# A change to a kernel

A Trainium2 kernel in raw Bass. Each change is traced through the code before it is run; then its result is given, and at the end why.

## The inputs

From the reference program:

~~~python
D_MODEL = 1024
BATCH = 1
SEQ = 256
DEPTH = 1
MEM_LEN = 256
EPS = 1e-6
SSD_HEADS = 16
SSD_HEAD_DIM = 64
SSD_WIDTH = SSD_HEADS * SSD_HEAD_DIM
SSD_GROUPS = 4
SSD_STATE = 128
CONV_WIDTH = 4
SSD_CHUNK = 128
CONV_CH = SSD_WIDTH + 2 * SSD_GROUPS * SSD_STATE
DA_HEADS = 8
DA_HEAD_DIM = 64
DA_V_DIM = 2 * DA_HEAD_DIM
DA_WIDTH = DA_HEADS * DA_V_DIM
Q_BLOCK = 128
NUM_BUCKETS = 32
MAX_DISTANCE = 128
IN_SIZES = (SSD_WIDTH, CONV_CH, SSD_HEADS, DA_WIDTH, DA_WIDTH, DA_WIDTH)
IN_WIDTH = SSD_WIDTH + CONV_CH + SSD_HEADS + 3 * DA_WIDTH
MIX_WIDTH = SSD_WIDTH + DA_WIDTH
CROSS_HEADS = 4
CROSS_HEAD_DIM = D_MODEL // CROSS_HEADS
D_FF = 2816
DEPTH_2 = 2
N_MIXERS = 4
N_MEM = 256
NEG = -1e30
D_FF_2 = ((8 * D_MODEL // 3 + 255) // 256) * 256
POOL_WINDOWS = (2, 4, 8, 16)
POOL_GROUP = D_MODEL // len(POOL_WINDOWS)
NSA_HEADS = 16
NSA_KV_HEADS = 4
NSA_HEAD_DIM = D_MODEL // NSA_HEADS
NSA_CMP_BLOCK = 32
NSA_CMP_STRIDE = 16
NSA_SEL_BLOCK = 64
NSA_N_SELECT = 16
def setup_inputs(seed=0):
    out = dict(first_inputs(seed))
    for name, value in second_inputs(seed + 1).items():
        if name != "x":
            out[name + "_2"] = value
    return out
def setup_inputs(seed=0):
    import zlib
    import numpy as np
    out = dict(_drawn_inputs(seed))
    spreads = {}
    factors = {'norm_ffn1_w': 4.556,
     'conv_b': 6.933,
     'd_skip': 6.235,
     'ssd_norm_w': 4.716,
     'lambda_k1': 3.31,
     'lambda_k2': 2.981,
     'subln_w': 6.307,
     'norm_cross_w': 8.0,
     'norm_mem_w': 8.0,
     'norm_ffn2_w': 8.0,
     'ffn1_norm_2': 5.314,
     'mix_norm_2': 3.936,
     'xattn_norm_2': 8.0,
     'mem_norm_2': 8.0,
     'ffn2_norm_2': 6.51,
     'pool_b_2': 3.233,
     'nsa_cmp_pos_2': 2.759,
     'final_norm_2': 2.806}
    for name, (base, spread) in spreads.items():
        noise = np.random.default_rng([zlib.crc32(name.encode()), seed]).standard_normal(out[name].shape)
        drawn = base * np.exp(spread * noise) if base else spread * noise
        out[name] = __import__('jax').numpy.asarray(drawn.astype(out[name].dtype))
    for name, factor in factors.items():
        out[name] = (out[name] * factor).astype(out[name].dtype)
    return out
~~~

## The kernel

This version passes the check below. Parts that the changes do not touch are left out, as marked.

~~~python
from contextlib import ExitStack
import math
import numpy as np
import concourse.bass as bass
from concourse import mybir
F32 = mybir.dt.float32
F32R = mybir.dt.float32r
BF16 = mybir.dt.bfloat16
ALU = mybir.AluOpType
ACT = mybir.ActivationFunctionType
AX_X = mybir.AxisListType.X
P = 128
S = 256
# ... lines 14 to 44 left out
DOUBLE = 4
COLS = {}
def _cols():
    at = 0
# ... lines 49 to 57 left out
K_IDENT, K_TRIU, K_SEGMASK, K_CAUSAL, K_CMPMASK, K_ANYVIS, K_ONES, K_LATER, K_PAIR, K_INVCNT, NCONST = 0, 128, 256, 384, 640, 672, 674, 802, 930, 932, 996
# ... lines 59 to 74 left out
class Position:
    def __init__(self):
# ... lines 77 to 81 left out
        self.stat = 0
# ... lines 83 to 90 left out
def program(nc, weights, cols, consts, rows, dtw, w2c, relb, onehot, x_in, mems, out, toep):
# ... lines 92 to 94 left out
    with ctx:
        def sb(name, shape, dt=F32):
            return ctx.enter_context(nc.sbuf_tensor(name, shape, dt))
        def sem(name):
            return ctx.enter_context(nc.semaphore(name))
        raw = sb("raw", [P, RAW, 2048])
        w_hi = sb("w_hi", [P, SPL, 2048], F32R)
        w_lo = sb("w_lo", [P, SPL, 2048], F32R)
        x = sb("x", [P, KC, S])
        xT = sb("xT", [P, KC, 2, S], F32R)
        xT_hi, xT_lo = xT[:, :, 0, :], xT[:, :, 1, :]
        mT = sb("mT", [P, KC, 2, S], F32R)
# ... lines 107 to 120 stand in the diff
        minus_half = sb("minus_half", [P, 16])
        small = sb("small", [P, 512])
        dtw_hi = sb("dtw_hi", [P, KC, 64], F32R)
        dtw_lo = sb("dtw_lo", [P, KC, 64], F32R)
        arena_at = -(-nc.sbuf_base // 32) * 32
        arena = sb("arena", [P, ARENA])
        more_hidden = nc.alloc_sbuf_tensor_at("more_hidden", [P, KF - 12, 2, S], F32R, offset=arena_at + 4 * A_HIDDEN)
        PS = ctx.enter_context(nc.psum_tensor("PS", [P, 8, 512], F32))
# ... lines 129 to 141 left out
        rcol, var, var2 = (stat[:, i:i + 2] for i in (0, 4, 6))
        r1, r2 = stat[:, 8:10], stat[:, 10:12]
        mcols, mvar = stat[:, 12:16], stat[:, 16:20]
# ... lines 145 to 148 left out
        ident = con[:, K_IDENT:K_IDENT + P]
# ... lines 150 to 171 left out
        def heads(v, n, w):
            return v.unsqueeze(2).broadcast_to([P, n, w])
# ... lines 174 to 204 left out
        mhi_ready = sem("mhi_ready")
        mlo_ready = sem("mlo_ready")
        sq_ready = sem("sq_ready")
        sq2_ready = sem("sq2_ready")
        pool_step = sem("pool_step")
        acc_ready = sem("acc_ready")
# ... lines 211 to 217 stand in the diff
        scaled = sem("scaled")
        normed = sem("normed")
        bank_free = [sem(f"bank_free{i}") for i in range(4)]
        gain_ready = sem("gain_ready")
        msq_ready = sem("msq_ready")
        macc_ready = sem("macc_ready")
# ... lines 224 to 230 stand in the diff
        x_logits = sem("x_logits")
        x_max = sem("x_max")
        x_exp = sem("x_exp")
        x_prob = sem("x_prob")
        x_turned = sem("x_turned")
        x_probT = sem("x_probT")
# ... lines 237 to 349 left out
        def _(sp):
# ... lines 351 to 354 left out
            sp.dma_start(con[:], consts).then_inc(setup, 16)
# ... lines 356 to 371 left out
        def _(pool):
# ... lines 373 to 381 left out
            def chain(instruction):
                steps[0] += 1
                instruction.then_inc(pool_step, 1)
                pool.wait_ge(pool_step, steps[0])
# ... lines 386 to 393 left out
            def statistic(dst, double=False, chunks=KC):
                n = at.stat
                for c in range(1, chunks):
                    pool.wait_ge(sq_ready, KC * n + c + 1)
                    last = pool.tensor_tensor(acc[:, 0, :], sq[:, 0, :] if c == 1 else acc[:, 0, :], sq[:, c, :], ALU.add)
                    if double:
                        chain(last)
                        pool.wait_ge(sq2_ready, c + 1)
                        last = pool.tensor_tensor(acc[:, 1, :], sq2[:, 0, :] if c == 1 else acc[:, 1, :], sq2[:, c, :],
# ... lines 403 to 407 left out
                if not double:
# ... lines 409 to 416 left out
                at.stat += 1
            def memory_statistics():
# ... lines 419 to 421 left out
                for i in range(2):
# ... lines 423 to 426 left out
                    pool.tensor_tensor(acc[:, i, :], v[:, 0, :], v[:, 1, :], ALU.add).then_inc(macc_ready, 1)
                pool.wait_ge(mvar_ready, 1)
                pool.tensor_tensor(mcols, mvar, minus_half[:, 0:4], ALU.pow).then_inc(mcol_ready, 1)
# ... lines 430 to 432 left out
            for i, stage in enumerate(STAGES):
# ... lines 434 to 442 left out
                if stage == "mixer":
# ... lines 444 to 446 left out
                    pool.wait_ge(rrow_ready, at.stat)
                    pool.dma_start(both[:], bass.AP(tensor=toep.tensor, offset=0, ap=[[1, P], [384, 4], [1, S]])
# ... lines 449 to 452 left out
                    pool.dma_start(area(A_BIAS, 4, S),
                                   bass.AP(tensor=toep.tensor, offset=4 * 384, ap=[[1, P], [384, 4], [1, S]])
# ... lines 455 to 468 left out
        def _(pe):
            at = Position()
            def mm3(out, lh, ll, rh, rl, start, stop):
                pe.matmul(out, lh, rh, start=start, stop=False, skip_group_check=True)
                pe.matmul(out, lh, rl, start=False, stop=False, skip_group_check=True)
                return pe.matmul(out, ll, rh, start=False, stop=stop, skip_group_check=True)
# ... lines 475 to 487 left out
            def statistic_sums(double=False, bank=0):
                pe.wait_ge(acc_ready, at.stat + 1)
                for j in range(4 if double else 2):
                    last = pe.matmul(PS[:, bank, j:j + 1], acc[:, j // 2, (j % 2) * P:(j % 2 + 1) * P],
                                     con[:, K_ONES:K_ONES + 1], start=True, stop=True, skip_group_check=True)
                last.then_inc(sum_done, 1)
            def square_sums(bank, order):
                for c in order:
                    if c is None:
                        pe.wait_ge(acc_ready, at.stat + 1)
                    else:
                        pe.wait_ge(sq_ready, KC * at.stat + c + 1)
                    v = acc[:, 0, :] if c is None else sq[:, c, :]
                    for j in range(2):
# ... lines 502 to 513 stand in the diff
                split_done = xlo_ready if src == "x" else mlo_ready
                pe.wait_ge(lo_ready, n + 1)
                for part, first in ((0, 0), (0, 4), (1, 0), (1, 4)) if fresh is None else ((0, 0), (1, 0), (0, 4), (1, 4)):
                    for k in range(first, first + 4):
                        if fresh is not None and part == 0:
                            pe.wait_ge(split_done, fresh * KC + k + 1)
                        o = PS[:, bank, part * 256:(part + 1) * 256]
# ... lines 521 to 548 left out
            def ffn():
                n0, f0 = at.tile, at.ffn
                double = at.norm - 1 == DOUBLE
                def paired(n, slot, bank, fresh=None, mid=None, halves=False, mid_at=(0, 4)):
                    if halves and fresh is not None:
                        for first in (0, 4):
                            pe.wait_ge(lo_ready if first else first_lo, n + 1)
                            for part in range(2):
                                for k in range(first, first + 4):
                                    pe.wait_ge(xhi_ready, k + 1)
                                    w = k * 256 + part * P
                                    pe.matmul(PS[:, bank + part, 0:S], w_hi[:, slot, w:w + P], xT_hi[:, k, :],
                                              start=k == 0, stop=False, skip_group_check=True)
                                    pe.matmul(PS[:, bank + part, 0:S], w_lo[:, slot, w:w + P], xT_hi[:, k, :],
                                              start=False, stop=k == KC - 1, skip_group_check=True)
                            for part in range(2):
                                for k in range(first, first + 4):
                                    pe.wait_ge(xlo_ready, k + 1)
                                    w = k * 256 + part * P
                                    last = pe.matmul(PS[:, bank + part, S:2 * S], w_hi[:, slot, w:w + P], xT_lo[:, k, :],
                                                     start=False, stop=k == KC - 1, skip_group_check=True)
# ... lines 570 to 573 left out
                    for part, first in ((0, 0), (0, 4), (1, 0), (1, 4)) if fresh is None else ((0, 0), (1, 0), (0, 4), (1, 4)):
                        for k in range(first, first + 4):
# ... lines 576 to 580 left out
                            pe.matmul(PS[:, bank + part, :], w_hi[:, slot, w:w + P],
                                      xT[:, k].rearrange("p a b -> p (a b)"), start=k == 0, stop=False,
                                      skip_group_check=True)
                            last = pe.matmul(PS[:, bank + part, 0:S], w_lo[:, slot, w:w + P], xT_hi[:, k, :],
                                             start=False, stop=k == KC - 1, skip_group_check=True)
# ... lines 586 to 591 left out
                if f0 and not double:
# ... lines 593 to 597 left out
                elif not double:
                    statistic_row()
                for i in range(1, FI):
                    first, second = None, None
                    if i == 1 and double:
# ... lines 603 to 608 left out
                    gate_up(2 * i + 1, second, (0, 0))
                at.norm += 1
                def memory_sums():
                    pe.wait_ge(macc_ready, 2)
                    pe.wait_ge(up_taken, FI)
                    for j in range(4):
                        last = pe.matmul(PS[:, 7, j:j + 1], acc[:, j // 2, (j % 2) * P:(j % 2 + 1) * P],
# ... lines 616 to 626 stand in the diff
                    for k in range(KF):
                        m, c = divmod(d * KF + k, 16)
                        n = n0 + 2 * FI + m
                        if c == 0:
                            pe.wait_ge(lo_ready, n + 1)
                        if d == 0 and k % 2 == 0:
                            pe.wait_ge(hlo_ready, f0 + k // 2 + 1)
                        right = hidden_part(k // 2)[:, k % 2]
                        pe.matmul(PS[:, d % 4, :], w_hi[:, n % SPL, c * P:(c + 1) * P], right.rearrange("p a b -> p (a b)"),
                                  start=k == 0, stop=False, skip_group_check=True)
                        last = pe.matmul(PS[:, d % 4, 0:S], w_lo[:, n % SPL, c * P:(c + 1) * P], right[:, 0, :],
                                         start=False, stop=k == KF - 1, skip_group_check=True)
# ... lines 639 to 650 left out
            def cross():
# ... lines 652 to 659 left out
                def logits(h, b):
                    evacuated(f"q{h}")
                    evacuated(f"k{h}")
                    for t in range(TT):
                        for c in range(2):
                            last = pe.matmul(PS[:, b, t * S:(t + 1) * S], q[:, 2 * h + c, t * P:(t + 1) * P],
                                             k[:, 2 * h + c, :], start=c == 0, stop=c == 1, skip_group_check=True)
                    last.then_inc(x_logits, 1)
                def turn_probs(h, b):
                    pe.wait_ge(x_prob, h0 + h + 1)
                    for t in range(TT):
                        for m in range(TT):
                            last = pe.transpose(PS[:, b, m * S + t * P:m * S + (t + 1) * P],
                                                s[:, h % 2, t, m * P:(m + 1) * P], ident)
                    last.then_inc(x_turned, 1)
                def weigh(h, b):
                    evacuated(f"v{h}")
                    pe.wait_ge(x_probT, h0 + h + 1)
                    for c in range(2):
                        at0 = h * X_DIM + c * P
                        for m in range(TT):
                            last = pe.matmul(PS[:, b, c * S:(c + 1) * S], v[:, m, at0:at0 + P], wT[:, h % 2, m, :],
                                             start=m == 0, stop=m == 1, skip_group_check=True)
# ... lines 683 to 692 left out
                pe.wait_ge(rrow_ready, at.stat)
# ... lines 694 to 729 left out
            def pool_cross():
# ... lines 731 to 750 left out
                def logits(h, b):
                    evacuated(f"q{h}")
                    evacuated(f"k{h}")
                    for t in range(TT):
                        for c in range(2):
                            last = pe.matmul(PS[:, b, t * S:(t + 1) * S], q[:, 2 * h + c, t * P:(t + 1) * P],
                                             k[:, 2 * h + c, :], start=c == 0, stop=c == 1, skip_group_check=True)
                    last.then_inc(x_logits, 1)
                def turn_probs(h, b):
                    pe.wait_ge(x_prob, h0 + h + 1)
                    for t in range(TT):
                        for m in range(TT):
                            last = pe.transpose(PS[:, b, m * S + t * P:m * S + (t + 1) * P],
                                                s[:, h % 2, t, m * P:(m + 1) * P], ident)
                    last.then_inc(x_turned, 1)
                def weigh(h, b):
                    evacuated(f"v{h}")
                    pe.wait_ge(x_probT, h0 + h + 1)
                    for c in range(2):
                        at0 = h * X_DIM + c * P
                        for m in range(TT):
                            last = pe.matmul(PS[:, b, c * S:(c + 1) * S], v[:, m, at0:at0 + P], wT[:, h % 2, m, :],
                                             start=m == 0, stop=m == 1, skip_group_check=True)
# ... lines 774 to 781 left out
                pe.wait_ge(rrow_ready, at.stat)
# ... lines 783 to 792 left out
                pe.wait_ge(rrow_ready, at.stat)
# ... lines 794 to 826 left out
            def mixer():
# ... lines 828 to 831 left out
                def turn_xs(j):
# ... lines 833 to 836 left out
                    for m in range(TT):
                        for c in range(2):
                            last = pe.transpose(PS[:, j % 2, m * 256 + c * P:m * 256 + (c + 1) * P],
                                                xsT[:, j % 2, c, m * P:(m + 1) * P], ident)
                    last.then_inc(xs_turned, 1)
                def segment(i):
                    if i >= 2:
                        pe.wait_ge(y_taken, i - 1)
                    pe.matmul(PS[:, i % 2, :], ident16[:], mask16[:].unsqueeze(1).broadcast_to([P, 4, P]),
                              start=True, stop=False, skip_group_check=True)
                    pe.wait_ge(lb_ready, i + 1)
                    pe.matmul(PS[:, i % 2, :], con[:, K_LATER:K_LATER + P], lb[:, i % 2].rearrange("p a b -> p (a b)"),
                              start=False, stop=True, skip_group_check=True).then_inc(seg_done, 1)
                def couple(i):
# ... lines 851 to 853 left out
                    pe.matmul(PS[:, 2 + m, 0:P], bT[:, g, m * P:(m + 1) * P], cT[:, g, m * P:(m + 1) * P],
                              start=True, stop=True, skip_group_check=True).then_inc(cb_done, 1)
                def scan(i):
                    g, m = i // 2, i % 2
                    pe.wait_ge(m_ready, i + 1)
                    for r in range(4):
                        h = 4 * g + r
                        last = pe.matmul(PS[:, m, r * 64:(r + 1) * 64], seg[:, m, r, :],
                                         xdt[:, m, h * 64:(h + 1) * 64], start=True, stop=True, skip_group_check=True)
                    if m == 1:
                        last = pe.matmul(PS[:, m, 256:512], cT[:, g, P:2 * P], prevT[:, g, :],
                                         start=True, stop=True, skip_group_check=True)
                    last.then_inc(y_done, 1)
                def turn_y(g, b):
                    pe.wait_ge(y_scaled, g + 1)
                    for c in range(2):
                        for m in range(TT):
                            last = pe.transpose(PS[:, b, c * 256 + m * P:c * 256 + (m + 1) * P],
                                                xn[:, m, (2 * g + c) * P:(2 * g + c + 1) * P], ident)
                    last.then_inc(y_turned, 1)
                def logits(h, b):
# ... lines 875 to 880 left out
                    for c in range(2):
                        f = slice(64 * c, 64 * c + 64)
                        pe.matmul(PS[:, b + c, 0:P], q[f, e, 0:P], k[f, e, 0:P], start=True, stop=True,
                                  skip_group_check=True)
                        last = pe.matmul(PS[:, b + c, P:3 * P], q[f, e, P:2 * P], k[f, e, :], start=True, stop=True,
                                         skip_group_check=True)
                    last.then_inc(logits_done, 1)
                def turn_probs(h, b):
# ... lines 889 to 891 left out
                    for k in range(3):
                        last = pe.transpose(PS[:, b, k * P:(k + 1) * P], ds[:, h % 2, 0, k * P:(k + 1) * P], ident)
                    last.then_inc(prob_turned, 1)
                def weigh(h, b, taken_o=None):
# ... lines 896 to 902 left out
                    pe.matmul(PS[:, b, 0:P], w[:, 0:P], v[:, 0, f], start=True, stop=True, skip_group_check=True)
                    pe.matmul(PS[:, b, P:2 * P], w[:, P:2 * P], v[:, 0, f], start=True, stop=False,
                              skip_group_check=True)
                    pe.matmul(PS[:, b, P:2 * P], w[:, 2 * P:3 * P], v[:, 1, f], start=False, stop=True,
                              skip_group_check=True).then_inc(pv_done, 1)
                def turn_o(h, b):
                    pe.wait_ge(o_scaled, h + 1)
                    for t in range(TT):
                        last = pe.transpose(PS[:, b, 256 + t * P:256 + (t + 1) * P], do[:, h % 2, t, :], ident)
# ... lines 912 to 924 left out
                pe.wait_ge(rrow_ready, at.stat)
# ... lines 926 to 934 left out
                for m in range(TT):
                    last = pe.transpose(PS[:, 3, 256 + m * 16:256 + (m + 1) * 16],
                                        area(A_DTT, S)[0:16, m * P:(m + 1) * P], ident[0:16, 0:16])
# ... lines 938 to 940 left out
                triu, ones = con[:, K_TRIU:K_TRIU + P], con[:, K_ONES:K_ONES + P]
                next_proj("x", False)
                pe.wait_ge(la_ready, 1)
                pe.matmul(PS[:, 3, 32:64], triu, la, start=True, stop=True, skip_group_check=True)
                pe.matmul(PS[:, 3, 64:80], ones, la[:, 0:16], start=True, stop=True,
                          skip_group_check=True).then_inc(lc_done, 1)
# ... lines 947 to 959 left out
                for g in range(4):
                    last = pe.transpose(PS[:, 2, g * P:(g + 1) * P], bT[:, g, 0:P], ident)
# ... lines 962 to 967 left out
                for g in range(4):
                    last = pe.matmul(PS[:, 2 + g // 2, (g % 2) * 256:(g % 2 + 1) * 256], btok[:, g, :], xdte[:, g, :],
                                     start=True, stop=True, skip_group_check=True)
# ... lines 971 to 1050 left out
            def nsa():
# ... lines 1052 to 1083 left out
                pe.wait_ge(rrow_ready, at.stat)
# ... lines 1085 to 1139 left out
                def logits(i):
# ... lines 1141 to 1144 left out
                    for a in range(2):
                        o = PS[:, 2 - 2 * (i % 2) + a, :].rearrange("p (b s) -> p b s", b=2)
                        pe.matmul(o[:, :, 0:nk], q[64 * a:64 * a + 64, c, t * P:(t + 1) * P],
                                  kk[64 * a:64 * a + 64, c // 2, :, 0:nk], start=True, stop=False,
                                  skip_group_check=True)
                    for a in range(2):
                        o = PS[:, 2 - 2 * (i % 2) + a, :].rearrange("p (b s) -> p b s", b=2)
                        last = pe.matmul(o[:, :, t * P:(t + 1) * P], ident16[:],
                                         mask16[:].unsqueeze(1).broadcast_to([P, 2, P]), start=False, stop=True,
                                         skip_group_check=True)
# ... lines 1155 to 1230 left out
        def _(act):
# ... lines 1232 to 1292 left out
            def statistic_row(dst, double=False, bank=1):
                act.wait_ge(row_done, at.stat + 1)
# ... lines 1295 to 1300 left out
            def ffn():
# ... lines 1302 to 1317 left out
                double = at.norm - 1 == DOUBLE
# ... lines 1319 to 1354 left out
                if f0 == 0:
                    act.wait_ge(mrow_done, 1)
# ... lines 1357 to 1372 left out
            def evacuate(out, func=ACT.Copy, scale=rcol, split_next=True):
                act.wait_ge(rcol_ready, at.stat)
# ... lines 1375 to 1726 left out
            def nsa():
# ... lines 1728 to 1737 left out
                def gelu(i):
                    act.wait_ge(hid_turned, i + 1)
                    for c in range(2):
# ... lines 1741 to 1743 left out
                        else:
                            o = area(A_HIDC + 128 + c * 256, NSA_KV, 4, 16)[:, :, :, 0:NCMP]
                            v = v.unsqueeze(2).broadcast_to([P, NSA_KV, 4, NCMP])
# ... lines 1747 to 1781 left out
                for a in range(2):
                    last = act.activation(vbd[:, :, 64 * a:64 * a + 64],
                                          PS[:, 2, 0:128].rearrange("p (u d) -> p u d", u=2), ACT.Copy,
                                          scale=con[:, K_PAIR + a:K_PAIR + a + 1])
# ... lines 1786 to 1848 left out
        def _(dve):
            at = Position()
            steps = [0]
            def chain(instruction):
                steps[0] += 1
                instruction.then_inc(dve_step, 1)
                dve.wait_ge(dve_step, steps[0])
            def split(n, slot, raw_slot):
                dve.wait_ge(hi_ready, n + 1)
                dve.tensor_tensor(w_lo[:, slot, :], raw[:, raw_slot, :], w_hi[:, slot, :],
                                  ALU.subtract).then_inc(lo_ready, 1)
# ... lines 1860 to 1873 left out
            def low_part(c, src, name, hi, lo, hi_done, lo_done, n):
                dve.wait_ge(hi_done, KC * n + c + 1)
                dve.scalar_tensor_tensor(lo[:, c, :], src[:, c, :], column(name, c), hi[:, c, :],
                                         ALU.mult, ALU.subtract).then_inc(lo_done, 1)
            def first_presplit():
                dve.wait_ge(first_hi, 1)
                dve.tensor_tensor(w_lo[:, 0, 0:1024], raw[:, 0, 0:1024], w_hi[:, 0, 0:1024],
                                  ALU.subtract).then_inc(first_lo, 1)
                dve.wait_ge(setup_gain, 16)
                dve.wait_ge(setup_x, 16)
                for c in range(KC):
                    low_part(c, x, "ffn0", xT_hi, xT_lo, xhi_ready, xlo_ready, 0)
                    if c == 3:
                        dve.wait_ge(hi_ready, 1)
                        dve.wait_ge(first_lo, 1)
                        dve.tensor_tensor(w_lo[:, 0, 1024:2048], raw[:, 0, 1024:2048], w_hi[:, 0, 1024:2048],
                                          ALU.subtract).then_inc(lo_ready, 1)
                dve.wait_ge(first_hi, 2)
                dve.tensor_tensor(w_lo[:, 1, 0:1024], raw[:, 1, 0:1024], w_hi[:, 1, 0:1024],
                                  ALU.subtract).then_inc(first_lo, 1)
                dve.wait_ge(hi_ready, 2)
                dve.wait_ge(first_lo, 2)
                dve.tensor_tensor(w_lo[:, 1, 1024:2048], raw[:, 1, 1024:2048], w_hi[:, 1, 1024:2048],
                                  ALU.subtract).then_inc(lo_ready, 1)
                for n in range(2, SPL):
                    split(n, n, n)
# ... lines 1900 to 1905 stand in the diff
                dve.wait_ge(gain_ready, 1)
                at.norm += 1
                at.split += 1
            def presplit(add, pooled=False, split_last=True, keep=0):
                k = at.norm
                split_too = GAINS[k] != "fnorm"
                for c in range(KC + 2):
# ... lines 1913 to 1945 left out
            def statistic(dst, double=False, bank=0, between=None):
                n = at.stat
                dve.wait_ge(sum_done, n + 1)
                if double:
                    dve.tensor_scalar(var2, PS[:, 0, 2:4], 1.0 / D, None, ALU.mult)
                dve.tensor_scalar(var, PS[:, bank, 0:2], 1.0 / D, EPS, ALU.mult, ALU.add).then_inc(var_ready, 1)
                if between is not None:
                    between()
# ... lines 1954 to 1962 stand in the diff
                b = at.proj % 4
                src = PS[:, 4 + b, :].rearrange("p (a b) -> p a b", a=2)
                for t in range(TT):
                    w = slice(t * P, (t + 1) * P)
                    last = dve.tensor_tensor(out[:, :, w][:, :, ::-1], src[:, :, w],
                                             row[:, w].unsqueeze(1).broadcast_to([P, 2, P]), ALU.mult)
# ... lines 1969 to 1972 left out
            def evacuate(out, row, factor=None, split_next=True):
# ... lines 1974 to 1976 left out
                row2 = row.unsqueeze(1).broadcast_to([P, 2, S])
# ... lines 1978 to 1989 left out
            def ffn():
                n0, f0 = at.tile, at.ffn
                row2 = rrow[:].unsqueeze(1).broadcast_to([P, 2, S])
# ... lines 1993 to 2011 left out
                def hidden_lo(p, i):
                    dve.wait_ge(hhi_ready, f0 + i + 1)
                    v = hidden_part(i)
                    dve.tensor_tensor(v[:, :, 1, :], hid[:, p], v[:, :, 0, :], ALU.subtract).then_inc(hlo_ready, 1)
                double = at.norm - 1 == DOUBLE
                if double:
                    gate_sum(0, 0)
                    up_sum(0, 0)
                    dve.wait_ge(acc_ready, at.stat + 1)
# ... lines 2021 to 2031 left out
                if not double:
                    up_sum(0, 0)
                dve.wait_ge(rrow_ready, at.stat)
                scaled_gate(0, 0, False)
                product(0, 0, False)
                if not double:
                    next_split()
                hidden_lo(0, 0)
                def normed_residual(c0):
                    if double:
                        for c in range(c0, c0 + 2):
                            dve.scalar_tensor_tensor(x[:, c, :], x[:, c, :], column("bnorm", c), acc[:, 1, :],
# ... lines 2044 to 2053 left out
                next_split()
                half_residual(0)
                if f0 == 0:
                    dve.wait_ge(msum_done, 1)
                    dve.tensor_scalar(mvar, PS[:, 7, 0:4], 1.0 / D, EPS, ALU.mult, ALU.add).then_inc(mvar_ready, 1)
                next_split()
                border_low(0)
# ... lines 2061 to 2071 stand in the diff
                half_residual(2)
                next_split()
                border_low(2)
                half_residual(3)
                next_split()
                border_low(3)
                half_residual(4)
# ... lines 2079 to 2096 left out
            def mixer():
# ... lines 2098 to 2112 left out
                def take_xs(j):
# ... lines 2114 to 2118 left out
                    dve.tensor_tensor(xdt[:, :, f].rearrange("p m (a b) -> p m a b", a=4), src,
                                      dt4.unsqueeze(3).broadcast_to([P, TT, 4, 64]), ALU.mult)
                    dve.tensor_tensor(xn[:, :, f].rearrange("p m (a b) -> p m a b", a=4), src,
                                      skip.unsqueeze(1).unsqueeze(3).broadcast_to([P, TT, 4, 64]),
                                      ALU.mult).then_inc(xs_taken, 1)
                def spread(i):
# ... lines 2125 to 2128 left out
                    dve.tensor_tensor(lb[:, m], con[:, K_TRIU:K_TRIU + P].unsqueeze(1).broadcast_to([P, 4, P]),
                                      heads(la[:, h:h + 4], 4, P), ALU.mult).then_inc(lb_ready, 1)
                def coupled(i):
                    dve.wait_ge(cb_done, i + 1)
                    dve.wait_ge(e_ready, i + 1)
                    dve.tensor_tensor(seg[:, i % 2], seg[:, i % 2],
                                      PS[:, 2 + i % 2, 0:P].unsqueeze(1).broadcast_to([P, 4, P]),
                                      ALU.mult).then_inc(m_ready, 1)
                def take_y(i):
# ... lines 2138 to 2141 left out
                    if m == 1:
                        last = dve.tensor_tensor(y_tmp.rearrange("p (a b) -> p a b", a=4),
                                                 PS[:, m, 256:512].rearrange("p (a b) -> p a b", a=4),
                                                 heads(from_start[:, 4 * g:4 * g + 4], 4, 64), ALU.mult)
# ... lines 2146 to 2150 left out
                def y_low(g, b):
                    for c in range(2 * g, 2 * g + 2):
                        dve.wait_ge(y_hi, 2 * g + 2)
                        dve.scalar_tensor_tensor(mT_lo[:, c, :], PS[:, b, (c % 2) * S:(c % 2 + 1) * S],
                                                 column("ssd_norm", c), mT_hi[:, c, :], ALU.mult, ALU.subtract
                                                 ).then_inc(y_lo, 1)
                def biased(h, b):
                    p = h % 2
                    table = both if h < 4 else area(A_BIAS, 4, S)
# ... lines 2160 to 2163 left out
                    for t in range(TT):
                        nk, at0 = (t + 1) * P, t * P
                        bias = table[:, h % 4, (1 - t) * P:(1 - t) * P + nk]
                        last = dve.scalar_tensor_tensor(ds[:, p, :, at0:at0 + nk], PS[:, b:b + 2, at0:at0 + nk],
                                                        DA_DIM ** -0.5, bias.unsqueeze(1).broadcast_to([P, 2, nk]),
# ... lines 2169 to 2174 left out
                def combine(h):
# ... lines 2176 to 2182 left out
                    chain(dve.tensor_tensor(second, second, neg_lam.broadcast_to([P, 2]), ALU.mult))
# ... lines 2184 to 2188 left out
                def o_low(h, b):
                    dve.wait_ge(o_hi, h + 1)
                    src = PS[:, b, 256:512].rearrange("p (m i) -> p m i", m=TT)
                    dve.scalar_tensor_tensor(o_parts(h, 1), src[:, :, ::-1], subln2, o_parts(h, 0),
                                             ALU.mult, ALU.subtract).then_inc(o_lo, 1)
                def prepared():
# ... lines 2195 to 2200 left out
                    dve.tensor_copy(ident16[:], ident).then_inc(n_masks, 1)
                    dve.tensor_copy(mask16[:], con[:, K_SEGMASK:K_SEGMASK + P]).then_inc(n_masks, 1)
# ... lines 2203 to 2206 left out
                dve.wait_ge(rrow_ready, at.stat)
# ... lines 2208 to 2221 left out
                dve.tensor_scalar(dt_v, dt_u, 1.0, None, ALU.subtract).then_inc(dt_step, 1)
                dve.wait_ge(dt_step, 3)
                chain(dve.tensor_tensor(dt_v, dt_e, dt_v, ALU.subtract))
# ... lines 2225 to 2229 left out
                dve.scalar_tensor_tensor(la.rearrange("p (a b) -> p a b", a=2), dt_v.rearrange("p (a b) -> p a b", a=2),
                                         -1.0, a_exp.unsqueeze(1).broadcast_to([P, 2, 16]),
                                         ALU.mult, ALU.mult).then_inc(la_ready, 1)
                chain(dve.tensor_tensor(neg_lam, lam_e[:, 1:2], lam_e[:, 0:1], ALU.subtract))
# ... lines 2234 to 2242 left out
                dve.tensor_tensor(to_end, PS[:, 3, 64:80], lc[:, 0:16], ALU.subtract).then_inc(lc_ready, 1)
# ... lines 2244 to 2263 left out
                dve.tensor_tensor(area(A_XDTE, 16, 64), xdt[:, 0, :].rearrange("p (a b) -> p a b", a=16),
                                  heads(to_end, 16, 64), ALU.mult).then_inc(xdt_ready, 1)
# ... lines 2266 to 2344 left out
            def pool_cross():
# ... lines 2346 to 2349 left out
                def pooled(g):
# ... lines 2351 to 2356 left out
                    inv = con[:, K_INVCNT + 16 * g:K_INVCNT + 16 * g + 16]
                    chain(dve.tensor_tensor(w[:, :, 0:16], w[:, :, 0:16], inv.unsqueeze(1).broadcast_to([P, 2, 16]),
                                            ALU.mult))
                    chain(dve.scalar_tensor_tensor(h, w, 1.0 / WINDOWS[g], h, ALU.mult, ALU.subtract))
# ... lines 2361 to 2366 left out
                def probability(h):
# ... lines 2368 to 2370 left out
                    dve.tensor_tensor(s[:, p], s[:, p], heads(rsum[:, p, 0:2], 2, S), ALU.mult).then_inc(x_prob, 1)
                def result_lo(h, b):
                    dve.wait_ge(x_ohi, h0 + h + 1)
                    dve.tensor_tensor(head_part(h % 2, 1), PS[:, b, :].rearrange("p (a b) -> p a b", a=2),
                                      head_part(h % 2, 0), ALU.subtract).then_inc(x_olo, 1)
# ... lines 2376 to 2382 left out
                dve.wait_ge(rrow_ready, at.stat)
                for g in (3, 0, 1, 2):
                    last = dve.tensor_tensor(hp[:, 2 * g:2 * g + 2, 16:272],
                                             PS[:, g, :].rearrange("p (a b) -> p a b", a=2),
                                             rrow[:].unsqueeze(1).broadcast_to([P, 2, S]), ALU.mult)
# ... lines 2388 to 2404 left out
                dve.wait_ge(rrow_ready, at.stat)
# ... lines 2406 to 2444 left out
            def nsa():
# ... lines 2446 to 2457 left out
                def block_lo(i):
                    hi, lo = blk_parts(i)
                    dve.wait_ge(blk_hi, i + 1)
                    dve.tensor_tensor(lo, area(A_BLK, 2, 960)[:, i, :], hi, ALU.subtract).then_inc(blk_ready, 1)
                def prepared():
                    dve.tensor_copy(mask16[:], con[:, K_CAUSAL + P:K_CAUSAL + 2 * P]).then_inc(n_masks, 1)
# ... lines 2464 to 2467 left out
                dve.wait_ge(rrow_ready, at.stat)
# ... lines 2469 to 2498 left out
                dve.tensor_tensor(rows16, rows16, heads(cmp_max, 32, 16), ALU.subtract).then_inc(cmp_shifted, 1)
# ... lines 2500 to 2503 left out
                both = cmp_sum.rearrange("p (a b) -> p a b", a=2)
                chain(dve.tensor_tensor(both, both, gt[:, :, 0:48:3], ALU.mult))
                dve.tensor_tensor(rows16, rows16, heads(cmp_sum, 32, 16), ALU.mult).then_inc(cmp_prob, 1)
# ... lines 2507 to 2510 left out
                def probability(j):
# ... lines 2512 to 2519 left out
                    dve.tensor_tensor(v, v, heads(n_rate[:, p, :], 4, nk), ALU.mult).then_inc(n_prob, 1)
# ... lines 2521 to 2532 left out
                for i in range(2, n + 3):
# ... lines 2534 to 2545 left out
                    if i >= 4 and i % 2 == 0:
                        c = (i - 4) // 2
                        dve.wait_ge(n_ohi, c + 1)
                        dve.tensor_tensor(mT_lo[:, c, :], PS[:, 4 + c % 2, 0:S], mT_hi[:, c, :],
                                          ALU.subtract).then_inc(n_olo, 1)
# ... lines 2551 to 2555 left out
            def cross():
# ... lines 2557 to 2567 left out
                def probability(h):
# ... lines 2569 to 2571 left out
                    dve.tensor_tensor(s[:, p], s[:, p], heads(rsum[:, p, 0:2], 2, S), ALU.mult).then_inc(x_prob, 1)
                def result_lo(h, b):
                    dve.wait_ge(x_ohi, h0 + h + 1)
                    dve.tensor_tensor(head_part(h % 2, 1), PS[:, b, :].rearrange("p (a b) -> p a b", a=2),
                                      head_part(h % 2, 0), ALU.subtract).then_inc(x_olo, 1)
# ... lines 2577 to 2579 left out
                dve.wait_ge(rrow_ready, at.stat)
# ... lines 2581 to 2615 left out
            for i, stage in enumerate(STAGES):
# ... lines 2617 to 2632 left out
                elif stage == "finalnorm":
                    statistic(rcol, bank=4)
                    dve.wait_ge(row_done, at.stat)
                    for c in range(0, KC, 2):
                        dve.wait_ge(scaled, c + 2)
                        dve.tensor_tensor(x[:, c:c + 2, :], x[:, c:c + 2, :],
                                          PS[:, 5, 0:S].unsqueeze(1).broadcast_to([P, 2, S]), ALU.mult).then_inc(normed, 1)
# ... lines 2640 to 2656 left out
def _constants():
    con = np.zeros((P, NCONST), np.float32)
# ... lines 2659 to 2686 left out
def kernel(**inp):
# ... lines 2688 to 2699 left out
    for stage in STAGES:
# ... lines 2701 to 2703 left out
        elif stage == "cross":
            k, v, q, o = crosses[n_cross]
            n_cross += 1
            parts = {"q": _tiles_k1024(q), "k": _tiles_k1024(k), "v": _tiles_k1024(v)}
# ... lines 2708 to 2712 left out
        elif stage == "poolx":
# ... lines 2714 to 2716 left out
            parts = {"q": _tiles_k1024(q), "k": _tiles_k1024(k), "v": _tiles_k1024(v)}
# ... lines 2718 to 2740 left out
        at, n = COLS[name]
        cols[:, at:at + n] = _feature_cols(v)
    con, onehot = _constants()
# ... lines 2744 to 2759 left out
~~~

## The check

Each version is built for the chip and then run in the instruction-level simulator with its race detector on. The run must end, and the outputs must be finite and agree with the reference within bounds. A version can fail by a data race, a semaphore race, a deadlock, NaN or inf, wrong values, a read of memory that it has not written, or a refusal by the build. The simulator fills memory that was never written with NaN and refuses most reads of bytes that still belong to an earlier tile. The race detector takes semaphore waits and drains, with what follows from them, as order. Queue order serves between TensorE's matmuls and transposes, except in the row-tile case below; on another engine it does not order a compute instruction's write after an earlier compute instruction's read, whatever the distance. It also counts as data races, when nothing orders them, two engines on one PSUM bank and 32-partition quadrant, reads included; two matmuls from different row tiles of one tiling mode into one bank and quadrant; and two Pool instructions in which different Q7 cores both read or both write the same 16 partitions, the cores being counted from each operand's start partition. A wait on an engine's compute instruction covers its earlier compute instructions. Most reads of SBUF or PSUM bytes last written under another tensor's name are refused, padding included.

## Change 1, to the kernel above

~~~diff
--- before.py
+++ after.py
@@ -107,14 +107,17 @@
         mT_hi, mT_lo = mT[:, :, 0, :], mT[:, :, 1, :]
         hT = sb("hT", [P, 4, 2, S], F32R)
         both = sb("both", [P, 4, S])
-        acc, diag = both[:, 0:2, :], both[:, 2:4, :]
+        acc = both[:, 0:2, :]
         rrow = sb("rrow", [P, S])
         mrows = sb("mrows", [P, 2, S])
         stat = sb("stat", [P, 20])
         col = sb("col", [P, NCOLS])
+        con_at = -(-nc.sbuf_base // 32) * 32
         con = sb("con", [P, NCONST])
+        ident_r = nc.alloc_sbuf_tensor_at("ident_r", [P, P], F32R, offset=con_at + 4 * K_IDENT)
         row = sb("row", [P, NROWS])
         ident16 = sb("ident16", [P, P], BF16)
+        parts = sb("parts", [P, 2, 4], F32R)
         mask16 = sb("mask16", [P, P], BF16)
         csm = sb("csm", [P, 96])
         sums = sb("sums", [P, 80])
@@ -211,7 +214,7 @@
         sum_done = sem("sum_done")
         var_ready = sem("var_ready")
         rcol_ready = sem("rcol_ready")
-        diag_ready = sem("diag_ready")
+        parts_ready = sem("parts_ready")
         row_done = sem("row_done")
         rrow_ready = sem("rrow_ready")
         chunk_done = sem("chunk_done")
@@ -224,7 +227,7 @@
         msum_done = sem("msum_done")
         mvar_ready = sem("mvar_ready")
         mcol_ready = sem("mcol_ready")
-        mdiag_ready = sem("mdiag_ready")
+        mparts_ready = sem("mparts_ready")
         mrow_done = sem("mrow_done")
         mrow_ready = sem("mrow_ready")
         mstat_landed = sem("mstat_landed")
@@ -502,12 +505,17 @@
                         last = pe.matmul(PS[:, bank, j:j + 1], v[:, j * P:(j + 1) * P], con[:, K_ONES:K_ONES + 1],
                                          start=c == order[0] and j == 0, stop=c == order[-1], skip_group_check=True)
                 last.then_inc(sum_done, 1)
+            def rows_of_columns(bank, n):
+                for j in range(n):
+                    o = PS[:, bank, j * P:(j + 1) * P]
+                    pe.matmul(o, parts[:, 0, j:j + 1].broadcast_to([P, P]), ident_r[:], start=True, stop=False,
+                              skip_group_check=True)
+                    last = pe.matmul(o, parts[:, 1, j:j + 1].broadcast_to([P, P]), ident_r[:], start=False, stop=True,
+                                     skip_group_check=True)
+                return last
             def statistic_row(double=False, bank=1):
-                pe.wait_ge(diag_ready, at.stat + 1)
-                for j in range(2 if double else 1):
-                    last = pe.matmul(PS[:, bank, j * S:(j + 1) * S], con[:, K_ONES:K_ONES + P], diag[:, j, :],
-                                     start=True, stop=True, skip_group_check=True)
-                last.then_inc(row_done, 1)
+                pe.wait_ge(parts_ready, at.stat + 1)
+                rows_of_columns(bank, 4 if double else 2).then_inc(row_done, 1)
                 at.stat += 1
             def proj(n, slot, bank, src, rows_out, fresh=None, mid=None, mid2=None):
                 hi, lo = (xT_hi, xT_lo) if src == "x" else (mT_hi, mT_lo)
@@ -616,11 +624,8 @@
                                          con[:, K_ONES:K_ONES + 1], start=True, stop=True, skip_group_check=True)
                     last.then_inc(msum_done, 1)
                 def memory_rows():
-                    pe.wait_ge(mdiag_ready, 1)
-                    for i in range(2):
-                        last = pe.matmul(PS[:, 6, i * S:(i + 1) * S], con[:, K_ONES:K_ONES + P], diag[:, i, :],
-                                         start=True, stop=True, skip_group_check=True)
-                    last.then_inc(mrow_done, 1)
+                    pe.wait_ge(mparts_ready, 1)
+                    rows_of_columns(6, 4).then_inc(mrow_done, 1)
                 for d in range(KC):
                     if d >= 4:
                         pe.wait_ge(x_ready, KC * (at.norm - 2) + d - 3)
@@ -1900,6 +1905,7 @@
                 dve.wait_ge(dtw_hi_ready, 1)
                 dve.tensor_tensor(dtw_lo[:], dtw_raw, dtw_hi[:], ALU.subtract).then_inc(dtw_ready, 1)
                 dve.wait_ge(setup, 32)
+                dve.tensor_copy(ident_r[:], ident)
                 dve.tensor_tensor(column("pool_bs", 0, 8), column("pool_b", 0, 8), column("pool_s", 0, 8), ALU.mult)
                 dve.tensor_tensor(column("bnorm_ffn2", 0, 8), column("bnorm", 0, 8), column("ffn2", 0, 8),
                                   ALU.mult).then_inc(gain_ready, 1)
@@ -1954,9 +1960,9 @@
                 dve.wait_ge(rcol_ready, n + 1)
                 pair = [r1, dst] if double else [dst]
                 for j, v in enumerate(pair):
-                    last = dve.tensor_tensor(diag[:, j, :].rearrange("p (a b) -> p a b", a=2),
-                                             ident.unsqueeze(1).broadcast_to([P, 2, P]), heads(v, 2, P), ALU.mult)
-                last.then_inc(diag_ready, 1)
+                    chain(dve.tensor_copy(parts[:, 0, 2 * j:2 * j + 2], v))
+                    last = dve.tensor_tensor(parts[:, 1, 2 * j:2 * j + 2], v, parts[:, 0, 2 * j:2 * j + 2], ALU.subtract)
+                last.then_inc(parts_ready, 1)
                 at.stat += 1
             def evacuate_reversed(out, row, split_next=True):
                 dve.wait_ge(tile_used, at.tile + 1)
@@ -2061,11 +2067,8 @@
                 half_residual(1)
                 if f0 == 0:
                     dve.wait_ge(mcol_ready, 1)
-                    for i in range(2):
-                        last = dve.tensor_tensor(diag[:, i, :].rearrange("p (a b) -> p a b", a=2),
-                                                 ident.unsqueeze(1).broadcast_to([P, 2, P]),
-                                                 heads(mcols[:, 2 * i:2 * i + 2], 2, P), ALU.mult)
-                    last.then_inc(mdiag_ready, 1)
+                    chain(dve.tensor_copy(parts[:, 0, :], mcols))
+                    dve.tensor_tensor(parts[:, 1, :], mcols, parts[:, 0, :], ALU.subtract).then_inc(mparts_ready, 1)
                 next_split()
                 border_low(1)
                 next_split()
~~~

### Trace

1. The diff, hunk by hunk.
 - Buffers: `diag` goes, leaving `both[:, 2:4]` without that alias. `con_at` is recorded before `con`. `ident_r` [128,128] F32R is placed at `con_at + 4 * K_IDENT`. `parts` [128,2,4] F32R is new.
 - Semaphores: `diag_ready` becomes `parts_ready`, and `mdiag_ready` becomes `mparts_ready`.
 - PE: new `rows_of_columns(bank, n)`; `statistic_row` uses n = 2 or 4.
 - PE: `memory_rows` uses bank 6 with n = 4.
 - DVE setup: `dve.tensor_copy(ident_r[:], ident)` after `dve.wait_ge(setup, 32)`.
 - DVE `statistic`: hi/lo columns go into `parts`, replacing the diagonal product.
 - DVE `ffn`: `mcols` is split into `parts`, then `mparts_ready`.

2. Address of `ident_r`. `K_IDENT` is 0, so the offset is `con_at`. `con_at` is `nc.sbuf_base` rounded up to 32, taken directly before `con` is allocated; `arena_at` is formed the same way for `more_hidden`. `ident_r` holds 128 × 4 = 512 bytes per partition, which are `con` columns 0 to 127. `ident` is `con[:, K_IDENT:K_IDENT + P]`, so `ident_r` and `ident` are the same 512 bytes under two tensor names. The growth from `parts` is 32 bytes; no space sum is needed.

3. Can the PE product give the right row? With j = 0, the stationary operand is `parts[:, 0, 0:1]` broadcast to [128,128], and the moving operand is the identity. The Trainium skill's TensorE page says a matmul computes `lhsT.T @ rhs`, so out[m, n] = sum over k of parts[k] × I[k, n] = parts[n] on every output partition m. That is the row broadcast over 128 partitions. The second matmul adds the low part. For n = 2, columns 0 to 255 are written; for n = 4, columns 0 to 511, exactly one 2 KiB bank. The value is hi + lo, where lo = v − hi, so precision follows the same two-part scheme as the weights.

4. Does `start=True` for j = 1 ruin column block 0? The PSUM page of the Trainium skill says the first matmul of a group clears written bits over the bank but leaves data. Block 0 has received both its matmuls before j = 1 starts: hi with start, lo with stop. No later matmul adds to block 0. Its data stays, so this closes.

5. `parts` in `statistic`. Single: j = 0 writes `parts[:, 0, 0:2]` through `chain`, which increments `dve_step` and waits, so the subtract reads landed hi values. It then writes `parts[:, 1, 0:2]` and increments `parts_ready`. Double: columns 0:2 take `r1`, columns 2:4 take `dst`, and the second chain precedes the second subtract. The final increment also covers the first subtract, since a wait on an engine's compute instruction covers its earlier compute instructions. PE waits for `at.stat + 1`; counts go 1, 2, 3, one per statistic. No gap appears.

6. `parts` reuse. Does the next write overtake a PE read? For the first FFN, DVE passes `dve.wait_ge(rrow_ready, at.stat)` before it reaches the `mcols` split; the ACT `statistic_row` that gates the row begins with `act.wait_ge(row_done, at.stat + 1)`, behind the PE reads. For the next statistic, DVE waits `sum_done`, incremented by a PE matmul of the following norm, later in PE order than `memory_rows`. The memory reads are covered. The `mcols` split itself is a chained copy and then a subtract, with `mparts_ready` on the latter. It closes.

7. Removed buffer `diag`. Its bytes remain in `both`, and every printed reader and writer of `diag` is replaced in the diff: two PE readers and two DVE writers. The waits removed with the old blocks are the two renamed ones, and both have replacements.

8. `ident_r` before its first read. DVE waits `setup` 32, which is after the constants' landing as the passing code relied on, and copies. Input and output are identical ranges, so element i is read and rewritten in place with 0.0 or 1.0, exact in F32R. The copy precedes `gain_ready` and every `parts_ready` on DVE, so PE's wait on `parts_ready` covers it. Reads under `ident_r` are written under `ident_r`. That direction closes.

9. What of the other direction: who still reads those bytes under `con`? After the copy, the 512 bytes were last written under the name `ident_r`. `ident` is not redefined by the diff and still slices `con`. Printed readers later in the program:
 - DVE mixer `prepared`: `dve.tensor_copy(ident16[:], ident)`.
 - PE mixer: `turn_xs`, `turn_y`, `turn_probs`, the `ident[0:16, 0:16]` transpose of dt, and `bT` into `btok`.
 - PE `cross` and `pool_cross`: `turn_probs`, with `ident` as operand.

 Does anything rewrite columns 0 to 127 under `con` in between? The printed writer is the one DMA `sp.dma_start(con[:], consts).then_inc(setup, 16)`. DVE's copy comes after the setup wait, so the DMA precedes it, and no other printed line writes `con`. The check refuses most reads of bytes last written under another tensor's name. The equal values do not matter to that rule.

10. Contrast with the other alias. `more_hidden` over `arena` is also a second name on the same bytes. There, the uses are different data in different stages, and a stage can write under its own name before it reads. Here `con` is written once and then needed under both names for the rest of the run. The reads of `K_ONES` (columns 674 on), `K_TRIU` and the masks lie outside 0 to 127 and are unaffected, so the first FFN's statistics run through.

11. Which `ident` read comes first? The FFN's printed statistics use `ident_r`, `parts` and `K_ONES`. The mixer's transposes and `ident16` copy come afterwards. All follow the `ident_r` copy by DVE program order or through `parts_ready`, so the order of names is the same on every schedule.

12. Weighing. The matmul algebra, PSUM flags, counts and reuse of `parts` close by the lines cited. The surviving fault is the stale name: reads of `con[:, 0:128]` after `ident_r` has overwritten those bytes. It depends on no timing. The forecast is a refused read of memory belonging to another tensor, at the first use of `ident` after the opening FFN.

Verdict before the run: it reads memory that it has not written, or goes out of bounds (chance of passing: 20 in 100).

### Result

The version read memory that it had not written, or went out of bounds.

~~~text
RuntimeError: Attempt to read data for sbuf tensor con (id: 18) accessed memory that's potentially conflicting with
  - ident_r_49 (line 117, 
~~~

## Trying a fix

Step 9 found this fault. The message names `con`, id 18, as the tensor read and `ident_r_49`, allocated at line 117, as the conflicting name; it is cut after that. `ident` needs bytes last written under `con`. A repair needs other bytes for `ident_r`; those `diag` used add no space.

~~~diff
--- before.py
+++ after.py
@@ -107,4 +107,5 @@
         mT_hi, mT_lo = mT[:, :, 0, :], mT[:, :, 1, :]
         hT = sb("hT", [P, 4, 2, S], F32R)
+        both_at = -(-nc.sbuf_base // 32) * 32
         both = sb("both", [P, 4, S])
         acc = both[:, 0:2, :]
@@ -113,7 +114,5 @@
         stat = sb("stat", [P, 20])
         col = sb("col", [P, NCOLS])
-        con_at = -(-nc.sbuf_base // 32) * 32
         con = sb("con", [P, NCONST])
-        ident_r = nc.alloc_sbuf_tensor_at("ident_r", [P, P], F32R, offset=con_at + 4 * K_IDENT)
         row = sb("row", [P, NROWS])
         ident16 = sb("ident16", [P, P], BF16)
@@ -129,4 +128,5 @@
         arena = sb("arena", [P, ARENA])
         more_hidden = nc.alloc_sbuf_tensor_at("more_hidden", [P, KF - 12, 2, S], F32R, offset=arena_at + 4 * A_HIDDEN)
+        ident_r = nc.alloc_sbuf_tensor_at("ident_r", [P, P], F32R, offset=both_at + 4 * 2 * S)
         PS = ctx.enter_context(nc.psum_tensor("PS", [P, 8, 512], F32))
         def area(at, *shape):
@@ -1906,5 +1906,4 @@
                 dve.tensor_tensor(dtw_lo[:], dtw_raw, dtw_hi[:], ALU.subtract).then_inc(dtw_ready, 1)
                 dve.wait_ge(setup, 32)
-                dve.tensor_copy(ident_r[:], ident)
                 dve.tensor_tensor(column("pool_bs", 0, 8), column("pool_b", 0, 8), column("pool_s", 0, 8), ALU.mult)
                 dve.tensor_tensor(column("bnorm_ffn2", 0, 8), column("bnorm", 0, 8), column("ffn2", 0, 8),
@@ -1959,4 +1958,5 @@
                     between()
                 dve.wait_ge(rcol_ready, n + 1)
+                dve.tensor_copy(ident_r[:], ident)
                 pair = [r1, dst] if double else [dst]
                 for j, v in enumerate(pair):
~~~

`con` keeps its bytes. Each statistic rewrites `ident_r` where `diag` was written, so the mixer's DMA into `both` cannot leave it stale, and `parts_ready` covers the copy. The old waits that guarded `diag` should order the reuse, and the DMA rewrites all of `both` before bias reads. No SBUF is added. The risks are a left-out reader of those `both` bytes, the alias address, or a numerical or ordering fault that the refused read hid. Chance of passing: 77 in 100.

The patched version passed the check.

The run confirms that no read of `con` meets bytes last written under `ident_r` any more, and that the rewrite of `ident_r` over `both` passes the race detector; it was not run on a chip. Other bytes for `ident_r` are one repair; the run does not show that a repair needs them. The patch cures the fault and keeps the split columns and the F32R product. It gives up the single setup copy: each `statistic` now refills `ident_r`, and `memory_rows` relies on an earlier refill. That the waits which guarded `diag` also order this reuse rests partly on left-out lines.

## Why change 1 failed

The rule comes from the check's text: most reads of bytes last written under another tensor's name are refused, whatever the values. Before the change nothing printed wrote the identity columns but the constants' DMA, under the name through which `ident` reads them.

The code points to no harm on a chip (not run): the copy covers the identical range with 0.0 and 1.0, so the bytes should keep their values. Only the checker objects.

The trace in hindsight. Step 9 decided it. Steps 11 and 12 then put the refusal after the opening FFN; the message as printed does not name the reader, so that place is only likely.

The list of readers in step 9 leaves out the printed `turn_o` of the mixer, whose transpose also takes `ident`. The recounted numbers hold: 512 bytes for `ident_r`, 32 for `parts`, columns 0 to 511 for n = 4.

Step 6 rests partly on left-out lines, since the call of `memory_rows` and the increment of `rrow_ready` are not printed. Step 10's account of `more_hidden` is a guess about its stages. The patched version keeps the same `parts` code and PE product, which settles steps 3 to 6 for the simulator.

To carry over. When a change places a second tensor name over bytes already in use and writes through it, list every read through the old name that comes before the old name writes those bytes again: under this check an in-place copy of equal values still changes the owner of the bytes.
